# A change to a kernel

A Trainium2 kernel in raw Bass. Each change is traced through the code before it is run; then its result is given, and at the end why.

## The inputs

From the reference program:

~~~python
D_MODEL = 1024
BATCH = 1
SEQ = 2048
DEPTH = 1
CHUNK = 64
Q_BLOCK = 128
N_MIXERS = 3
D_FF = 4 * D_MODEL
EPS = 1e-6
A_HEADS = 8
A_HEAD_DIM = D_MODEL // (2 * A_HEADS)
A_V_DIM = 2 * A_HEAD_DIM
POOL_WINDOWS = (2, 4, 8, 16)
POOL_GROUP = D_MODEL // len(POOL_WINDOWS)
C_HEADS = 8
C_HEAD_DIM = D_MODEL // C_HEADS
C_KV_HEADS = 2
IDX_HEADS = 8
IDX_DIM = 64
TOPK_MAX = 256
C_SPLIT_SIZES = (C_HEADS * C_HEAD_DIM, C_KV_HEADS * C_HEAD_DIM, C_KV_HEADS * C_HEAD_DIM,
                 IDX_HEADS * IDX_DIM, IDX_DIM, IDX_HEADS)
C_IN = sum(C_SPLIT_SIZES)
kernel_name = "hybrid_diffattn_pool_dsa_trunk"
_drawn_inputs = setup_inputs
def setup_inputs(seed: int = 0) -> dict:
    key = jax.random.key(seed)
    ks = jax.random.split(key, 24)
    f32 = jnp.float32
    nA, nB, nC = _n_layers_of(0), _n_layers_of(1), _n_layers_of(2)
    def w(k, shape, fan_in, gain=1.0):
        return jax.random.normal(k, shape, f32) * (gain * fan_in ** -0.5)
    def g(k, shape):
        return 1.0 + 0.02 * jax.random.normal(k, shape, f32)
    def lam(k, shape):
        return 0.1 * jax.random.normal(k, shape, f32)
    return {
        "x": jax.random.normal(ks[0], (BATCH, SEQ, D_MODEL), f32),
        "norm1_g": g(ks[1], (DEPTH, D_MODEL)),
        "norm2_g": g(ks[2], (DEPTH, D_MODEL)),
        "a_w_in": w(ks[3], (nA, D_MODEL, 3 * D_MODEL), D_MODEL),
        "a_q_norm_g": g(ks[4], (nA, A_HEAD_DIM)),
        "a_k_norm_g": g(ks[5], (nA, A_HEAD_DIM)),
        "a_lambda_q1": lam(ks[6], (nA, A_HEAD_DIM)),
        "a_lambda_k1": lam(ks[7], (nA, A_HEAD_DIM)),
        "a_lambda_q2": lam(ks[8], (nA, A_HEAD_DIM)),
        "a_lambda_k2": lam(ks[9], (nA, A_HEAD_DIM)),
        "a_subln_g": g(ks[10], (nA, A_V_DIM)),
        "a_w_out": w(ks[11], (nA, A_HEADS * A_V_DIM, D_MODEL), A_HEADS * A_V_DIM, 0.5),
        "b_w_group": w(ks[12], (nB, len(POOL_WINDOWS), POOL_GROUP, POOL_GROUP), POOL_GROUP),
        "b_scale": g(ks[13], (nB, D_MODEL)),
        "c_w_in": w(ks[14], (nC, D_MODEL, C_IN), D_MODEL),
        "c_q_norm_g": g(ks[15], (nC, C_HEAD_DIM)),
        "c_k_norm_g": g(ks[16], (nC, C_HEAD_DIM)),
        "c_w_out": w(ks[17], (nC, C_HEADS * C_HEAD_DIM, D_MODEL), C_HEADS * C_HEAD_DIM, 0.5),
        "mlp_w1": w(ks[18], (DEPTH, D_MODEL, D_FF), D_MODEL),
        "mlp_w2": w(ks[19], (DEPTH, D_FF, D_MODEL), D_FF, 0.5),
    }
def setup_inputs(seed=0):
    import zlib
    import numpy as np
    out = dict(_drawn_inputs(seed))
    spreads = {}
    factors = {'norm1_g': 3.651,
     'norm2_g': 4.854,
     'a_q_norm_g': 7.743,
     'a_k_norm_g': 6.673,
     'a_lambda_q1': 5.427,
     'a_lambda_k2': 8.0,
     'a_subln_g': 6.43}
    for name, (base, spread) in spreads.items():
        noise = np.random.default_rng([zlib.crc32(name.encode()), seed]).standard_normal(out[name].shape)
        drawn = base * np.exp(spread * noise) if base else spread * noise
        out[name] = __import__('jax').numpy.asarray(drawn.astype(out[name].dtype))
    for name, factor in factors.items():
        out[name] = (out[name] * factor).astype(out[name].dtype)
    return out
~~~

## The kernel

This version passes the check below. Parts that the changes do not touch are left out, as marked.

~~~python
from contextlib import ExitStack
from dataclasses import dataclass
import concourse.bass as bass
from concourse import mybir
F32 = mybir.dt.float32
F32R = mybir.dt.float32r
BF16 = mybir.dt.bfloat16
ACT = mybir.ActivationFunctionType
ALU = mybir.AluOpType
AX = mybir.AxisListType
P = 128
S, D, DFF = 2048, 1024, 4096
H, DH = 8, 64
HD = 2 * DH
# ... lines 15 to 17 left out
BANK = 512
TPB = BANK // P
EPS = 1e-6
SCALE = DH ** -0.5
# ... lines 22 to 26 left out
def banks_of(t):
    return t // TPB + 1
def bank_width(t, bank):
    return min(BANK, (t + 1) * P - bank * BANK)
def pieces_of(t, m):
    nb = banks_of(t)
    if nb == 1:
        return [(0, 1, 2 * m + t % 2)]
    if nb == 2:
        return [(0, 2, 2 * m)]
    if nb == 3:
        wide, narrow = (2, 0) if t % 2 else (0, 2)
        return [(2, 1, narrow + 1), (0, 2, wide)] if m else [(0, 2, wide), (2, 1, narrow)]
    return [(0, 2, 0), (2, 2, 2)]
def piece_keys(t, first, banks):
    return slice(first * BANK, min((first + banks) * BANK, (t + 1) * P))
def count_of(t):
    return len(pieces_of(t, 0))
def own_mask(t):
    return banks_of(t) <= 2
def masks_through(a, m):
    h, t = a // NT, a % NT
    return 2 * (h * sum(own_mask(i) for i in range(NT)) + sum(own_mask(i) for i in range(t))) + m + 1
GROUPS = sum(banks_of(t) for t in range(NT))
PIECES = sum(count_of(t) for t in range(NT))
WIDE = sum(count_of(t) for t in range(NT) if count_of(t) > 1)
def split(a):
    return a // NT, a % NT
def group_count(a, n):
    h, t = split(a)
    return h * GROUPS + sum(banks_of(i) for i in range(t)) + n + 1
def groups_through(a):
    return group_count(a, banks_of(a % NT) - 1)
def piece_count(a, m, k):
    h, t = split(a)
    return 2 * (h * PIECES + sum(count_of(i) for i in range(t))) + m * count_of(t) + k + 1
def scores_through(a):
    return piece_count(a, 1, count_of(a % NT) - 1)
def wide_count(a, m, k):
    h, t = split(a)
    return 2 * (h * WIDE + sum(count_of(i) for i in range(t) if count_of(i) > 1)) + m * count_of(t) + k + 1
def sums_through(a):
    h, t = split(a)
    return h * sum(count_of(i) > 1 for i in range(NT)) + sum(count_of(i) > 1 for i in range(t + 1))
def last_users():
    users, held = {}, {}
    for a in range(H * NT):
        for m in range(2):
            for k, (first, banks, place) in enumerate(pieces_of(a % NT, m)):
                users[a, m, k] = [held[b] for b in range(place, place + banks) if b in held]
                for b in range(place, place + banks):
                    held[b] = (a, m, k)
    return users
LAST_USERS = last_users()
def output_tile(h, j):
    return j - OUT0 if h == H - 1 else -2
def turn_order():
    order = [("qk", n) for n in range(NT - 1)]
    for a in range(H * NT):
        h, j = split(a)
        qk = [("qk", a + NT - 1)] if a + NT - 1 < H * NT else []
        p = [("p", a - 1, n) for n in range(banks_of((a - 1) % NT))] if a else []
# ... lines 89 to 91 left out
        if j >= BIG:
            order += qk + u + p + o
        else:
            order += p[:1] + p[1:2] + u + p[2:] + qk + o
    order += [("u", NT - OUT0 - 1, n) for n in range(2)]
    order += [("p", H * NT - 1, n) for n in range(banks_of(NT - 1))]
# ... lines 98 to 102 left out
TURNS = {what: i for i, what in enumerate(turn_order())}
# ... lines 104 to 136 left out
def attention_engines(nc, ctx, x, norm1_g, w_in, q_g, k_g, lambdas, w_out, sub_g, norm2_g, o_dram, u_dram,
                      h_dram, u_ops, at, banks, mlp):
    def sb(name, shape, dt=F32):
        return ctx.enter_context(nc.sbuf_tensor(name, shape, dt))
    def sem(name):
        return ctx.enter_context(nc.semaphore(name))
    u_ring = at("u_ring", [P, US, 2, KT, P], F32R, 0)
    q_hi = at("q_hi", [P, 2, S], F32R, 64)
    q_lo = at("q_lo", [P, 2, S], F32R, 80)
    k_s = [at("k_s0", [P, 2, S], F32R, 32), at("k_s1", [P, 2, S], F32R, 96)]
# ... lines 147 to 149 left out
    pt_hi = at("pt_hi", [P, 2, BANK], F32R, 152)
    pt_lo = at("pt_lo", [P, 2, BANK], F32R, 156)
# ... lines 152 to 163 left out
    rows = mlp.rows
    qkv = rows[:, 0:6 * HD].rearrange("p (a c) -> p a c", a=2)
    qk_sq = rows[:, 6 * HD:6 * HD + 4 * (DH + 1)].rearrange("p (g d) -> p g d", g=4)
    qk_var = sb("qk_var", [P, 4])
    qk_rs = sb("qk_rs", [P, 4])
    qk_nat = sb("qk_nat", [P, 4, 2, DH])
    ident = sb("ident", [P, P])
    mask_l = sb("mask_l", [P, P], BF16)
    mask_r = sb("mask_r", [P, DH], BF16)
# ... lines 173 to 175 left out
    lam_v = sb("lam_v", [P, 4, DH])
    lam_w = qkv[:, 0, 0:2 * DH].rearrange("p (a d) -> p a d", a=2)
# ... lines 178 to 202 left out
    full = rows[:, 0:D].rearrange("p (n c) -> p n c", n=2)
# ... lines 204 to 206 left out
    def stage(pair, o):
        place = STAGE[pair, o][0]
        if place < 8:
            cols = slice(place // 2 * BANK, (place // 2 + 1) * BANK)
            return (q_hi, q_lo)[place % 2][:, :, cols]
        if place < 11:
            return p_stage[:, place - 8, 2 * BANK:4 * BANK].rearrange("p (k c) -> p k c", k=2)
        return y_stage[:, place - 11, :].rearrange("p (k c) -> p k c", k=2)
    def staged(pair, o, part):
        return stage(pair, o)[:, :, part * 2 * P:(part + 1) * 2 * P]
# ... lines 217 to 220 left out
    scores = banks[:, 0:4, :]
    flat = scores.rearrange("p b c -> p (b c)")
    turn = banks[:, 4:6, :]
    o_acc = banks[:, 6, :]
    proj = banks[:, 7, :]
    g1_loaded = sem("g1_loaded")
    consts_loaded, ident_set, consts_set = sem("consts_loaded"), sem("ident_set"), sem("consts_set")
# ... lines 228 to 241 left out
    q_hi_set, k_hi_set, q_lo_set, k_lo_set = (
        sem("q_hi_set"), sem("k_hi_set"), sem("q_lo_set"), sem("k_lo_set"))
    scored, piece_max, bias_set, exp_done = (
        sem("scored"), sem("piece_max"), sem("bias_set"), sem("exp_done"))
# ... lines 246 to 287 left out
    def low_weights(engine, hp, n):
        engine.wait_ge(w_hi_set, hp * 4 + n + 1)
        engine.tensor_tensor(w_piece(w_lo, n), raw_piece(n), w_piece(w_hi, n).bitcast(F32), ALU.subtract)\
            .then_inc(w_lo_set[n], 1)
    def pe_project(pe, n, half, quarters=(0, 1)):
        hp, j = split(n)
        if quarters[0] == 0:
            if half == 0 and n:
                pe.wait_ge(qkv_kept, n)
            if j == 0:
                for piece in (2 * half, 2 * half + 1):
                    pe.wait_ge(w_lo_set[piece], hp + 1)
            if hp == 0:
                pe.wait_ge(u_lo_set, n + 1)
            else:
                pe.wait_ge(u_loaded[n % US], 16 * ((n - NT) // US + 1))
        u = u_ring[:, n % US]
        for q in quarters:
            for kt in range(half * HALF + q * 2, half * HALF + q * 2 + 2):
                for part, w in ((0, w_hi), (0, w_lo), (1, w_hi)):
                    last = pe.matmul(proj[:, 0:3 * HD], u[:, part, kt, :], w[:, kt, :],
                                     start=(kt == 0 and part == 0 and w is w_hi),
                                     stop=(kt == KT - 1 and part == 1))
        if quarters[-1] == 1:
            last.then_inc(proj_half, 1)
    def act_keep_qkv(act, n):
        act.wait_ge(proj_half, 2 * n + 2)
        if n >= 2:
            act.wait_ge(qk_normed, n - 1)
            act.wait_ge(v_lo_set, n - 1)
        act.activation(qkv[:, n % 2, :], proj[:, 0:3 * HD], ACT.Copy).then_inc(qkv_kept, 1)
    def act_square_qk(act, n):
        act.wait_ge(qkv_kept, n + 1)
        if n:
            act.wait_ge(qk_var_set, n)
        act.activation(qk_sq[:, :, 0:DH], qkv[:, n % 2, 0:2 * HD].rearrange("p (g d) -> p g d", g=4),
                       ACT.Square, scale=DH ** -0.5).then_inc(qk_squared, 1)
    def dve_sum_qk(dve, n):
        dve.wait_ge(qk_squared, n + 1)
        if n:
            dve.wait_ge(qk_rs_set, n)
        dve.tensor_reduce(qk_var[:, :], qk_sq[:, :, :], AX.X, ALU.add).then_inc(qk_var_set, 1)
    def pool_factor_qk(pool, n):
        pool.wait_ge(qk_var_set, n + 1)
        if n:
            pool.wait_ge(qk_normed, n)
        pool.tensor_tensor(qk_rs[:, :], qk_var[:, :], minus_half[:, :], ALU.pow).then_inc(qk_rs_set, 1)
    def pool_norm_qk(pool, n):
        pool.wait_ge(qk_rs_set, n + 1)
        if n:
            pool.wait_ge(qk_turned, n)
        pool.tensor_tensor(
            qk_nat[:, :, :, :],
            qkv[:, n % 2, 0:2 * HD].rearrange("p (g d) -> p g d", g=4).unsqueeze(2)
            .to_broadcast([P, 4, 2, DH]),
            qk_rs[:, :].unsqueeze(2).unsqueeze(3).to_broadcast([P, 4, 2, DH]),
            ALU.mult).then_inc(qk_normed, 1)
    def act_v(act, n):
        hp, j = split(n)
        act.wait_ge(qkv_kept, n + 1)
        if hp >= 2:
            act.wait_ge(pv_done, (hp - 1) * GROUPS)
        act.activation(v_s[hp % 2][:, j, 0:HD], qkv[:, n % 2, 2 * HD:3 * HD], ACT.Copy).then_inc(v_hi_set, 1)
    def low_v(engine, n):
        hp, j = split(n)
        v = v_s[hp % 2]
        engine.wait_ge(v_hi_set, n + 1)
        engine.tensor_tensor(v[:, j, HD:2 * HD], qkv[:, n % 2, 2 * HD:3 * HD],
                             v[:, j, 0:HD].bitcast(F32), ALU.subtract).then_inc(v_lo_set, 1)
    def slot_of(*what):
        return TURNS[what] % 2
    def wait_slot(pe, *what):
        at = TURNS[what]
        if at < 2:
            return
        last = TURN_LIST[at - 2]
        if last[0] == "p":
            pe.wait_ge(pt_lo_set, group_count(last[1], last[2]))
        elif last[0] == "o":
            pe.wait_ge(ot_lo_set, 2 * last[1] + last[2] + 1)
        elif last[0] == "u":
            wait_rows_used(pe, last[1], last[2])
        else:
            pe.wait_ge(k_lo_set, last[1] + 1)
    def wait_rows_used(pe, t, n):
        pair = t // 2
        if t % 2 == 0:
            pe.wait_ge(u2_lo_set, NP * pair + n + 1)
            pe.wait_ge(u2_kept, 3 * pair + n + 1)
        elif n == 0:
            pe.wait_ge(u2_kept, 3 * pair + 3)
        else:
            pe.wait_ge(u2_sum_set, 4 * pair + 3)
    def pe_turn_qk(pe, n):
        slot = slot_of("qk", n)
        pe.wait_ge(qk_normed, n + 1)
        wait_slot(pe, "qk", n)
        for g in range(4):
            last = pe.transpose(turn[:, slot, g * P:(g + 1) * P],
                                qk_nat[:, g, :, :].rearrange("p a d -> p (a d)"), ident[:, :])
# ... lines 388 to 393 stand in the diff
        act.wait_ge(qk_turned, n + 1)
        if hp:
            act.wait_ge(scored, scores_through(n - NT))
        act.activation(q_hi[:, :, rows], turned(slot, 0), ACT.Copy, scale=g_q[:, :]).then_inc(q_hi_set, 1)
# ... lines 398 to 434 stand in the diff
        keys = piece_keys(t, first, banks)
        piece = flat[:, place * BANK:place * BANK + keys.stop - keys.start]
        dve.wait_ge(scored, piece_count(a, m, k))
        if own_mask(t):
            dve.memset(scores[0:DH, place + banks - 1, bank_width(t, banks - 1) - DH:bank_width(t, banks - 1)],
                       MASKED).then_inc(mask_set, 1)
            dve.wait_ge(mask_set, masks_through(a, m))
        if np == 1:
            dve.tensor_reduce(bias[:, par, m:m + 1], piece, AX.X, ALU.max, negate=True).then_inc(bias_set, 1)
            return
        dve.tensor_reduce(mx[:, m, k:k + 1], piece, AX.X, ALU.max).then_inc(piece_max, 1)
        if k == np - 1:
            dve.wait_ge(piece_max, wide_count(a, m, k))
            dve.tensor_reduce(bias[:, par, m:m + 1], mx[:, m, 0:np], AX.X, ALU.max, negate=True)\
               .then_inc(bias_set, 1)
    def act_exp(act, a, m, k):
        t, par = a % NT, a % 2
        if k == 0:
            act.wait_ge(bias_set, 2 * a + m + 1)
            if a == 0 and m == 0:
                act.wait_ge(u_normed, NT)
                act.wait_ge(u_turned, NT)
            if m == 0 and a >= 2:
                act.wait_ge(p_turned, groups_through(a - 2))
            if m == 1 and a:
                act.wait_ge(combined, a)
            for tile, plane, place in ((BIG, 0, 8), (BIG, 1, 10), (BIG + 1, 0, 9)):
                if a == ALL - NT + tile and m == plane:
                    act.wait_ge(u2_stored[place], 16 * STAGED[place])
        first, banks, place = pieces_of(t, m)[k]
        keys = piece_keys(t, first, banks)
        dst = (p_all[:, par, :] if m == 0 else p1)[:, keys]
        act.activation(dst, flat[:, place * BANK:place * BANK + keys.stop - keys.start], ACT.Exp,
                       bias=bias[:, par, m:m + 1],
                       accum_out=z_part[:, par, m, k:k + 1]).then_inc(exp_done, 1)
    def dve_combine(dve, a):
        t, par, np = a % NT, a % 2, count_of(a % NT)
        dve.wait_ge(exp_done, piece_count(a, 1, np - 1))
        zs = z_part[:, par, :, 0]
        if np > 1:
            if a >= 2:
                dve.wait_ge(z_inverted, a - 1)
            zs = z[:, par, :]
            dve.tensor_reduce(zs, z_part[:, par, :, 0:np], AX.X, ALU.add).then_inc(z_summed, 1)
            dve.wait_ge(z_summed, sums_through(a))
        if a >= 2:
            dve.wait_ge(o_low_set, a - 1)
        dve.reciprocal(rz[:, par, :], zs).then_inc(z_inverted, 1)
        dve.wait_ge(z_inverted, a + 1)
        dve.tensor_scalar(neg_c[:, par:par + 1], zs[:, 0:1], rz[:, par, 1:2], neg_lam[:, :],
                          ALU.mult, ALU.mult).then_inc(c_set, 1)
        dve.wait_ge(c_set, a + 1)
        cols = slice(0, (t + 1) * P)
        dve.scalar_tensor_tensor(p_all[:, par, cols], p1[:, cols], neg_c[:, par:par + 1],
                                 p_all[:, par, cols], ALU.mult, ALU.add).then_inc(combined, 1)
    def pe_turn_p(pe, a, n):
        if n == 0:
            pe.wait_ge(combined, a + 1)
        wait_slot(pe, "p", a, n)
        for c in range(bank_width(a % NT, n) // P):
            at = n * BANK + c * P
            last = pe.transpose(turn[:, slot_of("p", a, n), c * P:(c + 1) * P], p_all[:, a % 2, at:at + P],
                                ident[:, :])
        last.then_inc(p_turned, 1)
    def act_turned_p(act, a, n):
        g, width = group_count(a, n), bank_width(a % NT, n)
        act.wait_ge(p_turned, g)
        if g > 2:
            act.wait_ge(pv_done, g - 2)
        act.activation(pt_hi[:, g % 2, 0:width], turn[:, slot_of("p", a, n), 0:width], ACT.Copy)\
           .then_inc(pt_hi_set, 1)
    def dve_turned_p(dve, a, n):
        g, width = group_count(a, n), bank_width(a % NT, n)
        dve.wait_ge(pt_hi_set, g)
        dve.tensor_tensor(pt_lo[:, g % 2, 0:width], turn[:, slot_of("p", a, n), 0:width],
                          pt_hi[:, g % 2, 0:width].bitcast(F32), ALU.subtract).then_inc(pt_lo_set, 1)
    def pe_values(pe, a, n):
        h, t = split(a)
        g, nb, tiles = group_count(a, n), banks_of(t), bank_width(t, n) // P
        if n == 0 and a:
# ... lines 515 to 518 left out
        for c in range(tiles):
            v = v_s[h % 2][:, n * TPB + c, :]
            pe.matmul(o_acc[:, 0:2 * HD], pt_hi[:, g % 2, c * P:(c + 1) * P], v, start=(n == 0 and c == 0),
                      stop=False, skip_group_check=True)
            last = pe.matmul(o_acc[:, 0:HD], pt_lo[:, g % 2, c * P:(c + 1) * P], v[:, 0:HD], start=False,
                             stop=(n == nb - 1 and c == tiles - 1), skip_group_check=True)
# ... lines 525 to 556 left out
    def store_output(sp, a):
        h, t = split(a)
# ... lines 559 to 572 left out
    def low_w_out(engine, kt):
        engine.wait_ge(w_out_hi_set, kt + 1)
        engine.tensor_tensor(w_out_lo[:, kt, :], w_out_raw[:, kt, :], w_out_hi[:, kt, :].bitcast(F32),
                             ALU.subtract).then_inc(w_out_lo_set, 1)
    def load_o(sp, t):
# ... lines 578 to 585 left out
        cols = slice(0, D if t < NT - 2 else D - HD)
# ... lines 587 to 602 left out
    def pe_turn_o(pe, t):
        pe.wait_ge(o_loaded, 16 * (t + 1))
        for n in range(2):
            wait_slot(pe, "o", t, n)
            for c in range(HALF):
                kt = n * HALF + c
                rows = o_in[:, kt * P:(kt + 1) * P]
                if t >= NT - 2 and kt == KT - 1:
                    pe.wait_ge(o_normed, ALL - NT + t + 1)
                    rows = o_sum[:, t % 2, :]
                last = pe.transpose(turn[:, slot_of("o", t, n), c * P:(c + 1) * P], rows, ident[:, :])
            last.then_inc(o_turned, 1)
    def act_turned_o(act, t):
        for n in range(2):
# ... lines 617 to 619 left out
            act.activation(ot_hi[:, t % 2, n * BANK:(n + 1) * BANK], turn[:, slot_of("o", t, n), :], ACT.Copy,
                           scale=g_o[:, :]).then_inc(ot_hi_set, 1)
    def dve_turned_o(dve, t):
        for n in range(2):
            dve.wait_ge(ot_hi_set, 2 * t + n + 1)
            cols = slice(n * BANK, (n + 1) * BANK)
            dve.scalar_tensor_tensor(ot_lo[:, t % 2, cols], turn[:, slot_of("o", t, n), :], g_o[:, :],
                                     ot_hi[:, t % 2, cols].bitcast(F32), ALU.mult, ALU.subtract)\
               .then_inc(ot_lo_set, 1)
    def product_bank(t, d):
        return proj if t <= NT - OUT0 else scores[:, 2 * (t % 2) + d, :]
    def pe_product(pe, t, d, parts=(0, 1)):
        if parts[0] == 0:
# ... lines 633 to 639 left out
            elif t <= NT - OUT0 + 2:
                pe.wait_ge(exp_done, scores_through(ALL - 1))
            else:
                pe.wait_ge(h_set, 2 * (t - 2) + d + 1)
        cols = slice(d * BANK, (d + 1) * BANK)
        for part in parts:
            for kt in range(part * HALF, part * HALF + HALF):
                for o, w in ((ot_hi, w_out_hi), (ot_hi, w_out_lo), (ot_lo, w_out_hi)):
                    last = pe.matmul(product_bank(t, d)[:, 0:BANK], o[:, t % 2, kt * P:(kt + 1) * P], w[:, kt, cols],
# ... lines 649 to 652 left out
    def dve_residual(dve, t, d):
        part = xh[:, t % 2, d * BANK:(d + 1) * BANK]
        dve.wait_ge(multiplied, 2 * t + d + 1)
        dve.wait_ge(xr_loaded[t % 2], 16 * (t // 2 + 1))
        dve.tensor_tensor(part, product_bank(t, d)[:, 0:BANK], part, ALU.add).then_inc(h_set, 1)
# ... lines 658 to 680 left out
    def u2_bank(t, n):
        return scores[:, n, :] if t == NT - 1 else turn[:, slot_of("u", t, n), :]
# ... lines 683 to 696 left out
    def act_factor(act, t, o):
        pair = t // 2
        place, uses = STAGE[pair, o]
# ... lines 700 to 711 left out
        elif place < 8:
            act.wait_ge(scored, scores_through(ALL - NT + TPB * (place // 2 + 1) - 1))
# ... lines 714 to 743 left out
    def low_factor(dve, t, o):
# ... lines 745 to 749 left out
        dve.tensor_tensor(staged(pair, o, 1), by_k(row), staged(pair, o, 0).bitcast(F32), ALU.subtract)\
           .then_inc(u2_lo_set, 1)
    def dve_turned_u2(dve, t):
# ... lines 753 to 762 left out
        dve.tensor_tensor(sum_row, full[:, 0, :], u2_bank(t, 0), ALU.subtract).then_inc(u2_sum_set, 1)
        dve.wait_ge(u2_turned, 2 * t + 2)
        dve.wait_ge(u2_sum_set, 4 * pair + 1)
        dve.tensor_tensor(full[:, 0, :], u2_bank(t, 1), sum_row, ALU.subtract).then_inc(u2_sum_set, 1)
# ... lines 767 to 771 left out
        dve.tensor_tensor(full[:, 1, :], full[:, 1, :], full[:, 0, :], ALU.subtract).then_inc(u2_sum_set, 1)
# ... lines 773 to 776 left out
    def sync(sp):
# ... lines 778 to 796 left out
        for a in range(ALL):
            h, j = split(a)
# ... lines 799 to 802 left out
            if h == H - 1 and j < 2:
                if j == 0:
                    sp.wait_ge(scored, scores_through(a - 1))
# ... lines 806 to 821 left out
        for t in range(NT - OUT0, NT):
# ... lines 823 to 831 left out
            if t == NT - 3:
                sp.wait_ge(scored, scores_through(ALL - 1))
# ... lines 834 to 843 left out
        for place in (1, 3, 5, 7):
# ... lines 845 to 849 left out
    def gpsimd(pool):
# ... lines 851 to 878 left out
        def small_step(a, n):
            h, j = split(a)
# ... lines 881 to 894 left out
        def big_step(a, n):
            h, j = split(a)
# ... lines 897 to 919 left out
    def scalar(act):
# ... lines 921 to 935 left out
        with nc.allow_non_contiguous_dma("gains and lambdas, once"):
            for half in range(2):
                act.dma_start(g_q_raw[half * DH:(half + 1) * DH, :], q_g.rearrange("a d -> d a"))\
                  .then_inc(consts_loaded, 16)
                act.dma_start(g_k_raw[half * DH:(half + 1) * DH, :], k_g.rearrange("a d -> d a"))\
                  .then_inc(consts_loaded, 16)
            for n, v in enumerate(lambdas):
                act.dma_start(lam_v[:, n, :], v.to_broadcast([P, DH])).then_inc(consts_loaded, 16)
# ... lines 944 to 987 left out
        def small_step(a, n, nb):
            h, j = split(a)
# ... lines 990 to 1018 left out
        def big_step(a, n, nb):
            h, j = split(a)
            t = output_tile(h, j)
            np = count_of(j)
# ... lines 1023 to 1056 left out
        for a in range(ALL):
            nb = banks_of((a - 1) % NT) if a else 0
# ... lines 1059 to 1085 left out
    def vector(dve):
# ... lines 1087 to 1092 left out
        def low_u(j):
            dve.wait_ge(u_hi_set, j + 1)
            dve.tensor_tensor(u_ring[:, j % US, 1].rearrange("p k r -> p (k r)"),
                              flat[:, (j % 2) * D:(j % 2 + 1) * D],
                              u_ring[:, j % US, 0].rearrange("p k r -> p (k r)").bitcast(F32),
                              ALU.subtract).then_inc(u_lo_set, 1)
        def lambdas_and_gains():
# ... lines 1100 to 1106 left out
            dve.tensor_tensor(lam_d[:, :], lam_e[:, 1:2], lam_e[:, 0:1], ALU.subtract).then_inc(lam_step, 1)
            dve.wait_ge(lam_step, 3)
            dve.tensor_scalar(neg_lam[:, :], lam_d[:, :], LAMBDA_INIT, None, ALU.subtract)\
               .then_inc(lam_step, 1)
        dve.memset(qk_sq[:, :, DH:DH + 1], EPS).then_inc(eps_set, 1)
# ... lines 1112 to 1118 left out
        dve.memset(mask_l[:, :], 0.0).then_inc(consts_set, 1)
        dve.memset(mask_r[:, :], 0.0).then_inc(consts_set, 1)
        dve.wait_ge(consts_set, 2)
        dve.memset(mask_l[0:1, 0:DH], 1.0).then_inc(consts_set, 1)
        dve.memset(mask_r[0:1, :], MASKED).then_inc(consts_set, 1)
# ... lines 1124 to 1152 left out
        def small_step(a, n, nb):
            t = output_tile(*split(a))
# ... lines 1155 to 1177 left out
        def big_step(a, n, nb):
            h, j = split(a)
# ... lines 1180 to 1207 left out
        for a in range(ALL):
            nb = banks_of((a - 1) % NT) if a else 0
# ... lines 1210 to 1235 left out
    def tensor(pe):
        def turn_u(j):
# ... lines 1238 to 1240 left out
            for kt in range(KT):
                last = pe.transpose(scores[:, 2 * (j % 2) + kt // TPB, (kt % TPB) * P:(kt % TPB + 1) * P],
# ... lines 1243 to 1254 left out
        def late_values(a):
            nb = banks_of(a % NT)
            return range(nb - (2 if nb == TPB else 1), nb)
# ... lines 1258 to 1278 left out
        def small_step(a, n, nb):
            t = output_tile(*split(a))
# ... lines 1281 to 1302 left out
        def big_step(a, n, nb):
            h, j = split(a)
# ... lines 1305 to 1334 left out
        for a in range(ALL):
            nb = banks_of((a - 1) % NT) if a else 0
# ... lines 1337 to 1342 left out
        last = ALL - 1
# ... lines 1344 to 1366 left out
    last = LastTile(
        turn=lambda pe: pe_turn_u2(pe, NT - 1), wait_rows=lambda engine: engine.wait_ge(u2_lo_set, NP * (NT // 2)),
        act_turned=lambda act: act_turned_u2(act, NT - 1), act_sums=lambda act: act_sums_u2(act, NT - 1),
        dve_turned=lambda dve: dve_turned_u2(dve, NT - 1), dve_sums=lambda dve: dve_sums_u2(dve, NT - 1),
        store=lambda sp: store_u2(sp, NT - 1), all_multiplied=lambda engine: engine.wait_ge(multiplied, 2 * NT),
        wait_normed=lambda engine: engine.wait_ge(u2_normed, NT), wait_turned=lambda engine: engine.wait_ge(u2_turned, 2 * NT),
# ... lines 1373 to 1385 left out
LAST_ADDED = {quarter: p for p, quarter in enumerate(QUARTER_OF_Y)}
# ... lines 1387 to 1411 left out
class Mlp:
    def __init__(self, nc, ctx, at, u_ops, w1):
        def sem(name):
            return ctx.enter_context(nc.semaphore(name))
        self.rows = ctx.enter_context(nc.sbuf_tensor("rows", [P, 6 * HD + 4 * (DH + 1)], F32))
        self.u_ops = u_ops
        self.w1 = w1
        self.u = [at(f"u{n}", [P, TPB, 2, 2, P], F32R, kb) for n, kb in enumerate((96, 104, 112, 64, 72, 80, 88))]
        self.w = [at(f"w{n}", [P, 2, D], F32R, kb) for n, kb in enumerate((120, 128, 136, 160, 168))]
# ... lines 1421 to 1434 left out
    def load_first_w1(self, sp):
        for i, j in ((0, 0), (1, 0), (0, 1), (1, 1)):
            self.load_w1(sp, i, j, slice(j * 2 * P, (j + 1) * 2 * P))
# ... lines 1438 to 1441 left out
    def low_first_w1(self, engine, n):
        engine.wait_ge(self.mlp_w_hi_set, n + 1)
        engine.tensor_tensor(self.w[n][:, 1, :], self.w1_raw[:, n, 0, :], self.w[n][:, 0, :].bitcast(F32),
                             ALU.subtract).then_inc(self.w1_lo_set, 1)
def mlp_engines(nc, ctx, h_dram, w1, w2, out, at, banks, mlp, last_tile):
    def sem(name):
        return ctx.enter_context(nc.semaphore(name))
    y = at("y", [P, CT, D], F32, 0)
    hid = at("hid", [P, FT, CT * P], F32, 32)
    a_hi = at("a_hi", [P, 2, 2, BANK], F32R, 48)
    a_lo = at("a_lo", [P, 2, 2, BANK], F32R, 56)
    first_t1 = at("first_t1", [P, D], F32, 60)
    w2_raw = at("w2_raw", [P, 2, 2, D], F32, 176)
    s2 = at("s2", [P, 2, BANK], F32, 192)
    t1 = mlp.rows[:, 0:D]
    w1_raw = mlp.w1_raw
    def hidden(fh, th):
        return hid[:, 2 * fh:2 * fh + 2, th * BANK:(th + 1) * BANK]
# ... lines 1460 to 1469 left out
    def weight(w, part):
        return mlp.w[slot_of_weight(w)][:, part, :]
# ... lines 1472 to 1481 left out
    rows_of = [r.rearrange("(c i e p) d -> c e p i d", c=CHUNKS, i=TPB, p=P) for r in (h_dram, out)]
# ... lines 1483 to 1502 left out
    def weight_sum(engine, it, layer, name):
# ... lines 1504 to 1529 left out
        engine.tensor_tensor(place, ins[0], ins[1], ALU.subtract).then_inc(t_set[layer], 1)
    def sync(sp):
        def at(value):
            return value if isinstance(value, int) else sp.snap(value)
        def quarter(rows, c, q, tiles):
            th, dh = q
            return rows_of[rows][c, th][:, tiles, dh * BANK:(dh + 1) * BANK]
        def store_y(c, q):
            th, dh = q
            for half in range(2):
                tiles = slice(2 * half, 2 * half + 2)
                sp.wait_ge(y_added, ((c + 1) * NB - 1) * ADDS + 2 * LAST_ADDED[q] + half + 1)
                sp.dma_start(quarter(1, c, q, tiles),
                             y[:, th * TPB + 2 * half:th * TPB + 2 * half + 2, dh * BANK:(dh + 1) * BANK])\
                  .then_inc(y_stored[q], 16)
        def load_y(c, q):
# ... lines 1546 to 1548 left out
            sp.dma_start(y[:, th * TPB:(th + 1) * TPB, dh * BANK:(dh + 1) * BANK], quarter(0, c, q, slice(0, TPB)))\
              .then_inc(y_loaded[q], 16)
        def loads(b, it, chunk, first):
            w1_cols = [bass.ds(at(b * (FT * P) + j * 2 * P), 2 * P) for j in range(2)]
            w2_tiles = [bass.ds(at(b * FT + 2 * i), 2) for i in range(2)]
            def load_w2(i, j):
                sp.dma_start(w2_raw[:, i, j, :].rearrange("p (f c) -> p f c", f=2),
                             w2_view[:, w2_tiles[i], j * BANK:(j + 1) * BANK]).then_inc(w2_loaded[i][j], 16)
# ... lines 1557 to 1563 left out
            if first and chunk:
# ... lines 1565 to 1569 left out
            if first and chunk:
# ... lines 1571 to 1584 left out
            if first and chunk:
# ... lines 1586 to 1599 left out
    def gpsimd(pool):
        def low_w2(it, p):
            w = NP + p
            pool.wait_ge(w_hi_set, it * WEIGHTS + w + 1)
            pool.tensor_tensor(weight(w, 1), full_weight(it, w), weight(w, 0).bitcast(F32), ALU.subtract)\
                .then_inc(w2_lo_set, 1)
        def body(b, it, chunk, first):
# ... lines 1607 to 1623 left out
    def scalar(act):
# ... lines 1625 to 1656 left out
        def keep(it, p, place, func=ACT.Copy):
            wait_product(act, it, p)
            wait(act, a_lo_set, it * NP)
            act.activation(place, banks[:, UP_BANKS[p]:UP_BANKS[p] + 2, :], func).then_inc(kept_set, 1)
# ... lines 1661 to 1668 left out
        def body(b, it, chunk, first):
# ... lines 1670 to 1711 left out
    def vector(dve):
        def low_w1(it, p):
            dve.wait_ge(w_hi_set, it * WEIGHTS + p + 1)
            dve.tensor_tensor(weight(p, 1), full_weight(it, p), weight(p, 0).bitcast(F32), ALU.subtract)\
               .then_inc(w1_lo_set, 1)
        def low_a(it, p):
            dve.wait_ge(a_hi_set, it * NP + p + 1)
            dve.tensor_tensor(a_lo[:, p % 2], FULL_A[p], a_hi[:, p % 2].bitcast(F32), ALU.subtract)\
               .then_inc(a_lo_set, 1)
        def put_together(it, kept, p, place):
            dve.wait_ge(kept_set, it * 4 + kept)
            dve.wait_ge(u_used, it * 2 * NP + 2 * p + 2)
            dve.tensor_tensor(place, banks[:, UP_BANKS[p]:UP_BANKS[p] + 2, :], place, ALU.add).then_inc(summed_set, 1)
        def add(it, p, half):
            th, dh = QUARTER_OF_Y[p]
            tiles = slice(th * TPB + 2 * half, th * TPB + 2 * half + 2)
            part = y[:, tiles, dh * BANK:(dh + 1) * BANK]
# ... lines 1729 to 1734 left out
            dve.tensor_tensor(part, banks[:, at:at + 2, :], part, ALU.add).then_inc(y_added, 1)
        def body(b, it, chunk, first):
# ... lines 1737 to 1759 left out
            dve.tensor_tensor(a11, a11, a21, ALU.subtract).then_inc(s_set, 1)
            dve.wait_ge(s_set, it * 4 + S3)
            dve.tensor_tensor(s2[:, :, :], a22, a11, ALU.subtract).then_inc(s_set, 1)
            low_a(it, 2)
            if first:
                for q in LAST_ADDED:
                    dve.wait_ge(y_loaded[q], 16 * (chunk + 1))
            for p in range(NP):
# ... lines 1768 to 1773 left out
                if p == 0:
# ... lines 1775 to 1777 left out
                    dve.tensor_tensor(a12, a12, s2[:, :, :], ALU.subtract).then_inc(s_set, 1)
# ... lines 1779 to 1781 left out
    def tensor(pe):
        def up(it, p):
# ... lines 1784 to 1796 left out
            w_hi, w_lo = (weight(p, part).rearrange("p (k f) -> p k f", k=HALF) for part in range(2))
            for k2 in range(2):
# ... lines 1799 to 1801 left out
                for f in range(2):
                    for k in range(2):
                        for part, w in ((0, w_hi), (1, w_hi), (0, w_lo)):
                            last = pe.matmul(banks[:, UP_BANKS[p] + f, :],
                                             w[:, 2 * k2 + k, f * P:(f + 1) * P], u[:, :, part, k, :],
                                             start=(STARTS[p] and k2 == 0 and k == 0 and part == 0 and w is w_hi),
                                             stop=(k2 == 1 and k == 1 and w is w_lo), skip_group_check=True)
                last.then_inc(u_used, 1)
        def down(it, p):
# ... lines 1811 to 1820 left out
            b_hi, b_lo = (weight(NP + p, part).rearrange("p (f c) -> p f c", f=2) for part in range(2))
            for half in range(2):
                if p >= 2:
                    pe.wait_ge(y_added, it * ADDS + 2 * (p - 2) + half + 1)
                for t in (2 * half, 2 * half + 1):
                    for f in range(2):
                        for a, b in ((a_hi, b_hi), (a_hi, b_lo), (a_lo, b_hi)):
                            last = pe.matmul(banks[:, DOWN_BANKS[p] + t, :],
                                             a[:, p % 2, f, t * P:(t + 1) * P], b[:, f, :],
                                             start=(STARTS[p] and f == 0 and a is a_hi and b is b_hi),
                                             stop=(f == 1 and a is a_lo), skip_group_check=True)
                last.then_inc(y_done, 1)
        def body(b, it, chunk, first):
# ... lines 1834 to 1841 left out
def build_program(nc, x, norm1_g, norm2_g, a_w_in, a_q_norm_g, a_k_norm_g, a_lambda_q1, a_lambda_k1,
# ... lines 1843 to 1846 left out
    u_ops = nc.dram_tensor("u_factors", [CHUNKS, NP, 2, P, TPB, 4 * P], F32).ap()
    PLACE = 196
    base = -(-nc.sbuf_base // 32) * 32
    with ExitStack() as ctx:
        ctx.enter_context(nc.sbuf_tensor("place", [P, PLACE * 256], F32))
        def at(name, shape, dt, kb):
            return nc.alloc_sbuf_tensor_at(name, shape, dt, offset=base + kb * 1024)
        banks = ctx.enter_context(nc.psum_tensor("banks", [P, 8, BANK], F32))
        mlp = Mlp(nc, ctx, at, u_ops, mlp_w1[0])
        attention, last_tile = attention_engines(
            nc, ctx, x[0], norm1_g, a_w_in[0], a_q_norm_g, a_k_norm_g,
            [a_lambda_q1, a_lambda_k1, a_lambda_q2, a_lambda_k2], a_w_out[0], a_subln_g, norm2_g, o_dram, u_dram,
            h_dram, u_ops, at, banks, mlp)
        mlp_parts = mlp_engines(nc, ctx, h_dram, mlp_w1[0], mlp_w2[0], out[0], at, banks, mlp, last_tile)
# ... lines 1861 to 1897 left out
~~~

## The check

Each version is built for the chip and then run in the instruction-level simulator with its race detector on. The run must end, and the outputs must be finite and agree with the reference within bounds. A version can fail by a data race, a semaphore race, a deadlock, NaN or inf, wrong values, a read of memory that it has not written, or a refusal by the build. The simulator fills memory that was never written with NaN and refuses most reads of bytes that still belong to an earlier tile.

## Change 1, to the kernel above

~~~diff
--- before.py
+++ after.py
@@ -388,6 +388,8 @@
         last.then_inc(qk_turned, 1)
     def turned(slot, g, rows=slice(0, P)):
         return turn[rows, slot, g * 2 * P:(g + 1) * 2 * P].rearrange("p (m r) -> p m r", m=2)
+    def high_half(m, bank):
+        return slice(DH, P) if (m + bank) % 2 else slice(0, DH)
     def act_turned_qk(act, n):
         hp, j = split(n)
         slot, rows = slot_of("qk", n), slice(j * P, (j + 1) * P)
@@ -398,37 +400,57 @@
         act.activation(k_s[hp % 2][:, :, rows], turned(slot, 1), ACT.Copy).then_inc(k_hi_set, 1)
     def dve_turned_qk(dve, n):
         hp, j = split(n)
-        slot, rows, low = slot_of("qk", n), slice(j * P, (j + 1) * P), slice(DH, P)
+        slot, rows = slot_of("qk", n), slice(j * P, (j + 1) * P)
         k = k_s[hp % 2]
         dve.wait_ge(k_hi_set, n + 1)
         dve.scalar_tensor_tensor(q_lo[:, :, rows], turned(slot, 0), g_q[:, :],
                                  q_hi[:, :, rows].bitcast(F32), ALU.mult, ALU.subtract)\
            .then_inc(q_lo_set, 1)
-        dve.tensor_tensor(k[low, :, rows], turned(slot, 1, low), k[low, :, rows].bitcast(F32), ALU.subtract)\
-           .then_inc(k_lo_set, 1)
+        for m in range(2):
+            low = high_half(m, j // TPB + 1)
+            dve.tensor_tensor(k[low, m, rows], turned(slot, 1, low)[:, m, :], k[low, m, rows].bitcast(F32),
+                              ALU.subtract).then_inc(k_lo_set, 1)
+    def pe_high_scores(pe, a, m, k):
+        h, t = split(a)
+        rows = slice(t * P, (t + 1) * P)
+        first, banks, place = pieces_of(t, m)[k]
+        if LAST_USERS[a, m, k]:
+            pe.wait_ge(exp_done, max(piece_count(*user) for user in LAST_USERS[a, m, k]))
+        for bank in range(first, first + banks):
+            at, width = place + bank - first, bank_width(t, bank)
+            masked = bank == banks_of(t) - 1 and not own_mask(t)
+            if masked:
+                pe.matmul(scores[:, at, width - DH:width], mask_l[:, :], mask_r[:, :],
+                          start=True, stop=False, skip_group_check=True)
+            pe.matmul(scores[:, at, 0:width], q_hi[:, m, rows], k_s[h % 2][:, m, bank * BANK:bank * BANK + width],
+                      start=not masked, stop=False, skip_group_check=True)
+    def pe_low_scores(pe, a, m, k):
+        h, t = split(a)
+        rows = slice(t * P, (t + 1) * P)
+        first, banks, place = pieces_of(t, m)[k]
+        for bank in range(first, first + banks):
+            at, width = place + bank - first, bank_width(t, bank)
+            part = slice(0, P) if banks == 1 and banks_of(t) > 1 else high_half(m, bank)
+            last = pe.matmul(scores[:, at, 0:width], q_lo[part, m, rows],
+                             k_s[h % 2][part, m, bank * BANK:bank * BANK + width],
+                             start=False, stop=True, skip_group_check=True)
+        last.then_inc(scored, 1)
     def pe_scores(pe, a, m):
         h, t = split(a)
         if m == 0:
             if a == 0:
                 pe.wait_ge(u_lo_set, NT)
-            pe.wait_ge(k_lo_set, a + 1)
+            pe.wait_ge(k_lo_set, 2 * (a + 1))
             pe.wait_ge(q_lo_set, a + 1)
-        rows = slice(t * P, (t + 1) * P)
-        for k, (first, banks, place) in enumerate(pieces_of(t, m)):
-            if LAST_USERS[a, m, k]:
-                pe.wait_ge(exp_done, max(piece_count(*user) for user in LAST_USERS[a, m, k]))
-            for bank in range(first, first + banks):
-                at, width = place + bank - first, bank_width(t, bank)
-                keys = slice(bank * BANK, bank * BANK + width)
-                masked = bank == banks_of(t) - 1 and not own_mask(t)
-                if masked:
-                    pe.matmul(scores[:, at, width - DH:width], mask_l[:, :], mask_r[:, :],
-                              start=True, stop=False, skip_group_check=True)
-                pe.matmul(scores[:, at, 0:width], q_hi[:, m, rows], k_s[h % 2][:, m, keys],
-                          start=not masked, stop=False, skip_group_check=True)
-                last = pe.matmul(scores[:, at, 0:width], q_lo[:, m, rows], k_s[h % 2][:, m, keys],
-                                 start=False, stop=True, skip_group_check=True)
-            last.then_inc(scored, 1)
+        if banks_of(t) == 1:
+            pe_high_scores(pe, a, m, 0)
+            if m == 1:
+                pe_low_scores(pe, a, 0, 0)
+                pe_low_scores(pe, a, 1, 0)
+            return
+        for k in range(count_of(t)):
+            pe_high_scores(pe, a, m, k)
+            pe_low_scores(pe, a, m, k)
     def dve_max(dve, a, m, k):
         t, par, np = a % NT, a % 2, count_of(a % NT)
         first, banks, place = pieces_of(t, m)[k]
~~~

### Trace

1. Hunks in diff order.
- Adds `high_half(m, bank)`, a choice of partitions 0-63 or 64-127.
- `dve_turned_qk`: the low half of `k_s` now depends on m and bank. One `tensor_tensor` becomes two, each incrementing `k_lo_set` and reading `turn` slot banks 4 or 5.
- `pe_high_scores` and `pe_low_scores`: the score matmuls into banks 0-3 are split; the low one may use 64 rows. `scored` is incremented in the low part.
- `pe_scores`: the `k_lo_set` wait becomes `2 * (a + 1)`. For `banks_of(t) == 1`, both lows are issued in the m=1 call.

2. Do the halves match between writer and reader? For key tile j, bank b = j // 4, the low write goes to `high_half(m, b + 1)`, the complement of `high_half(m, b)`. With m=0: j=0 gives b=0, low rows 64-127, high rows 0-63. j=5 gives b=1, low rows 0-63, high rows 64-127. j=15 gives b=3, low rows 0-63. `qk_nat` has shape `[P, 4, 2, DH]` and holds each 64-wide vector twice, so the full 128-row product is q_hi·(k_hi + k_lo) in either placement. `pe_low_scores` takes `high_half(m, bank)`, giving q_lo·k_hi. Where it takes all rows (a one-bank piece of a wider tile), the sum is q_lo·(k_hi + k_lo). Only a low-by-low term is dropped, which is negligible. Values hold.

3. Are the operands legal? `turned(slot, 1, low)[:, m, :]` is [64, 128], the same as `k[low, m, rows]`. VectorE has one PSUM input and one SBUF input, starting at partition 0 or 64. The output is F32R in SBUF and the in-place read is exact. The q_lo and k_s slices start on the same partition, as a row tile needs. ACT wrote all 128 k rows before `k_hi_set`, so no byte is unwritten.

4. Can two row tiles meet in one PSUM bank? The Trainium skill's PSUM page says TensorE writes from different row tiles into one bank may collide. For t=5 (nb=2), m=0: bank 0 uses rows 0-63 into place 0, and bank 1 uses rows 64-127 into place 1. For t=0: m=0 uses rows 0-63 into PSUM bank 0, and m=1 uses rows 64-127 into bank 2. For t=15, pieces (0,2,0) and (2,2,2) each alternate, with full-row high matmuls between them. Adjacent half-row matmuls thus have different banks, and before a bank is refilled `pe_high_scores` waits for `exp_done` of its last users. This place is clean.

5. Accumulation flags: the mask matmul starts the bank with `start=True` on the last 64 columns. The high product then has `start=False`, adding there and overwriting elsewhere. The low adds last. For nb=1, high(m=0), high(m=1), low(m=0), low(m=1) touch separate banks, so no start clears the other's bits.

6. Can delaying the m=0 `scored` in nb=1 tiles stall? For t=2, high(m=1) waits for the user of bank 2, which is t=0's m=1: an earlier tile, not the current m=0. That wait is satisfiable. A stall would need PE work between the two `pe_scores` calls that depends on VectorE work queued behind `dve_max(a, 0, 0)`. Those step bodies are left out, so this stays possible but unshown.

7. `scored` counts: each piece still increments once, m=0 before m=1 for nb=1, so `piece_count` matches. `q_lo_set` keeps one increment per tile.

8. Who else waits on `k_lo_set`, now that it rises by 2 per tile? `pe_scores` is converted: a=0 waits 2, a=7 waits 16, a=127 waits 256. `wait_slot`, printed and outside the diff, still has
`pe.wait_ge(k_lo_set, last[1] + 1)`.
After tile n is complete the count is 2(n + 1). To cover the reads of tile n, the waiter needs 2(n + 1), but it asks n + 1.

9. Numbers for that wait. Turn 2 is ("qk", 2) and `last` is ("qk", 0): it waits 1, while tile 0's second subtraction (m=1) brings 2. Turn 14 is ("qk", 14), last ("qk", 12): it waits 13, met in the middle of tile 6. In the steady part, take j >= BIG with an order of `qk + u + p + o` and no u: qk(a + 15), p(a - 1, 0), p(a - 1, 1). The last shares a slot with qk(a + 15). With a=12 it waits `k_lo_set` >= 28, and 28 is reached once tile 13 is done, although tile 27 must be done (56). From then on the wait passes long in advance.

10. Does anything else order that slot reuse? The conflicting reads are ACT's q_hi and k_hi activations and VectorE's q_lo and two k_lo operations, all on `turn[:, slot]`. The PE writes are the p(a - 1, 1) transposes. `pe_turn_p` waits for `combined` only when n == 0, and its target a concerns tile a - 1, not the new qk turn. `pe_scores` of tile a waits 2(a + 1) = 26 for a=12 and q_lo_set 13, which is far below tile 27. The p(a - 1, 0) turn reuses the other slot. Only a wait for `pt_lo_set` of p(a - 1, 0) through `pe_values`, with a suitable VectorE order, could cover it; `pe_values` and the big steps are partly left out. It would need the values of n=0 ahead of the turn of n=1.

11. Initial turns: `qk_normed` >= n + 1 depends through Pool on `dve_sum_qk(n)`. If VectorE issues `dve_turned_qk(n - 2)` before that sum, these early turns may be ordered anyway; that order is left out. This weakens step 9's first trips, not the p turns.

12. Without the wait, PE writes a bank while ScalarE or VectorE may still read it. This is a same-bank access with no ordering, and the PSUM page calls it a collision as well as a data hazard. Reuse by p or by qk after qk recurs through all eight heads, so one uncovered trip suffices.

13. Weighing: arithmetic, halves, flags and row tiles hold. The main finding is the stale `last[1] + 1` in `wait_slot`, which leaves slots of `turn` released roughly by half the true count. The forecast is a data race on PSUM banks 4 and 5, with a stall from the delayed m=0 score as the second possibility.

Verdict before the run: it fails with a data race (chance of passing: 7 in 100).

### Result

The version failed with a data race.

~~~text
PsumBankConflict: PSUM bank conflict (core 0): PE WRITE(banks) and the earlier Activation READ(banks) both use PSUM bank 5, partitions 0-31, and nothing orders them: the earlier instruction is Activation instruction #136 and engine PE is only synchronized with Activation instructions through #133.
Prior Instruction I-3856 : ACT Activation out=[dt.float32r@k_s0_65_set+1920:[[4096, 128], [2048, 2], [1, 128]]] in=[dt.float32@banks_set+2816:[[4096, 128], [1, 256]], 0, 1, 0] func=ActivationFunctionType.Copy  update:S[k_hi_set]++1
Current Instruction I-15454 :  PE Matmult wait:S[k_lo_set]>=16 out=[dt.float32@banks_set+2560:[[4096, 128], [1, 128]]] in=[dt.float32@ident_set:[[128, 128], [1, 128]], dt.float32@qk_nat_set:[[512, 128], [1, 128]]] start_tensor_calc=True stop_tensor_calc=True is_transpose=True tile_size=(128, 128) tile_position=(0, 0) 
~~~

## Trying a fix

Step 8 found it. The PE transpose's `S[k_lo_set]>=16` is `last[1] + 1` for `("qk", 15)`; tile 7 already brings 16, tile 15 brings 32. The Activation read of bank 5, written to `k_s0` at 1920 (tile 15), stays unordered. The wait must count two increments per tile.

~~~diff
--- before.py
+++ after.py
@@ -369,5 +369,5 @@
             wait_rows_used(pe, last[1], last[2])
         else:
-            pe.wait_ge(k_lo_set, last[1] + 1)
+            pe.wait_ge(k_lo_set, 2 * (last[1] + 1))
     def wait_rows_used(pe, t, n):
         pair = t // 2
~~~

The wait becomes 32 for tile 15, reached only after both of its subtractions; they follow `k_hi_set`, so the Activation and VectorE reads of that slot are ordered before the transpose. The release point is again the last VectorE step of the tile, so no new stall comes from it. What remains open is a left-out wait on `k_lo_set` and the deferred m=0 `scored` of one-bank tiles. Both seem less likely than a pass. Chance of passing: 86 in 100.

The patched version passed the check.

The run confirms that with `2 * (last[1] + 1)` the build and run end without a race and with values in bounds; it was not run on a chip. This cures the fault: the slot is again released at the tile's last VectorE read, with no more order than before the change, and no part of the change is given up. The other printed wait, in `pe_scores`, already counts double. The forecast's worry about left-out waits and the delayed m=0 `scored` did not come true.

## Why change 1 failed

The deciding rule is that two engines need an order between their uses of one PSUM bank and quadrant; it is in the message and on the Trainium skill's PSUM page. Before the change, one increment per tile made `last[1] + 1` the exact count. That page reports an error and mostly wrong read data when such accesses overlap, so the results on a chip can be wrong (not run).

The trace in hindsight. The forecast was right. Step 8 decided it, and step 9 gave the arithmetic. Step 9's p turn at a=12 rests on the unprinted `BIG`, and step 10 on left-out parts of the big steps. Step 10's "Only" is too strong: the wait for `combined` before p(a - 1, 0) would cover that turn too, if VectorE's queue held `dve_turned_qk` of tile a + 15 ahead of `dve_combine` of tile a - 1. The reported pair is instead a turn from `qk_nat` after ("qk", 15), likely ("qk", 16): the same form as step 9's first two examples (turns 2 and 14) and step 12's "qk after qk", though no step names that pair. Step 11's guess that the first turns may be ordered anyway fits the message, which names a later one. Step 6's possible stall from the delayed m=0 score is settled for the simulator: the patched version keeps that order and ends. Its condition was too narrow, though: PE work that depends on ScalarE work queued behind `act_exp(a, 0, 0)` could stall in the same way.

To carry over. When a change alters how often a semaphore is incremented, find every wait on that semaphore, including those in shared helpers outside the diff such as `wait_slot`, and recount each threshold.
